# A change to a kernel

A Trainium2 kernel in raw Bass. Each change is traced through the code before it is run; then its result is given, and at the end why.

## The inputs

From the reference program:

~~~python
D_MODEL = 2048
BATCH = 1
SEQ = 256
DEPTH = 2
MIX_WIDTH = D_MODEL
EPS = 1e-6
BLOCK = 128
NEG = -1e30
SWA_WIDTH = MIX_WIDTH // 2
SWA_HEAD_DIM = 64
SWA_Q_HEADS = SWA_WIDTH // SWA_HEAD_DIM
SWA_KV_HEADS = 2
SWA_GROUP = SWA_Q_HEADS // SWA_KV_HEADS
WINDOW = 128
MLA_WIDTH = MIX_WIDTH - SWA_WIDTH
MLA_V_DIM = 128
MLA_HEADS = MLA_WIDTH // MLA_V_DIM
MLA_NOPE_DIM = 128
MLA_ROPE_DIM = 64
MLA_QK_DIM = MLA_NOPE_DIM + MLA_ROPE_DIM
Q_LORA_RANK = 384
KV_LORA_RANK = 256
ROPE_THETA = 10000.0
A_Q = SWA_Q_HEADS * SWA_HEAD_DIM
A_KV = SWA_KV_HEADS * SWA_HEAD_DIM
A_GATE = SWA_WIDTH
B_GATE = MLA_WIDTH
IN_WIDTH = A_Q + 2 * A_KV + A_GATE + Q_LORA_RANK + KV_LORA_RANK + MLA_ROPE_DIM + B_GATE
GRID_W = 64
CTX_LEN = 256
GLA_HEADS = 4
GLA_DK = 256
GLA_DV = 256
GLA_KEY_W = GLA_HEADS * GLA_DK
GLA_VAL_W = GLA_HEADS * GLA_DV
GLA_GATE_RANK = 16
GLA_TAU = 16.0
GLA_CHUNK = 64
CONV_W = D_MODEL // 2
CONV_K = 3
POOL_W = D_MODEL
POOL_WINDOWS = (2, 4, 8, 16)
LN_EPS = 1e-5
def setup_inputs(seed=0):
    out = dict(first_inputs(seed))
    for name, value in second_inputs(seed + 1).items():
        if name != "x":
            out[name + "_2"] = value
    return out
def setup_inputs(seed=0):
    import zlib
    import numpy as np
    out = dict(_drawn_inputs(seed))
    spreads = {}
    factors = {'attn_norm_g': 6.713,
     'swa_sinks': 3.79,
     'q_a_norm_g': 8.0,
     'kv_a_norm_g': 8.0,
     'final_norm_g': 2.761,
     'ctx_2': 6.278,
     'c_ctx_2': 8.0,
     'b_ada_2': 6.702,
     'w_gate_f_2': 8.0,
     'b_gate_f_2': 41.666,
     'w_gate_b_2': 8.0,
     'b_gate_b_2': 35.73,
     'gla_norm_w_2': 64.0,
     'pool_scale_2': 46.945}
    for name, (base, spread) in spreads.items():
        noise = np.random.default_rng([zlib.crc32(name.encode()), seed]).standard_normal(out[name].shape)
        drawn = base * np.exp(spread * noise) if base else spread * noise
        out[name] = jnp.asarray(drawn.astype(out[name].dtype))
    for name, factor in factors.items():
        out[name] = (out[name] * factor).astype(out[name].dtype)
    return out
~~~

## The kernel

This version passes the check below. Parts that the changes do not touch are left out, as marked.

~~~python
import concourse.bass as bass
from concourse import mybir
from contextlib import ExitStack
F32 = mybir.dt.float32
F32R = mybir.dt.float32r
ALU = mybir.AluOpType
ACT = mybir.ActivationFunctionType
AX = mybir.AxisListType
P = 128
TOK = 256
TT = TOK // P
D = 2048
KT = D // P
COLS = 512
# ... lines 15 to 17 left out
SLOTS = 8
RING = 4
SPLITS = 4
DEPTH = 2
# ... lines 22 to 27 left out
R_KV, R_Q, R_GATE, R_CONV = 4, 2, 2, 8
# ... lines 29 to 31 left out
R_LAT0 = R_CTX0 + R_KV
# ... lines 33 to 37 left out
N_LAYER = SLOTS * R_LAYER
GA, MIDQ, GB, MIDKV, OUTA, OUTB = 32, 48, 52, 68, 72, 88
G_GA, G_MIDQ, G_GB, G_MIDKV, G_OUTA, G_OUTB, G_LAYER = 4, 6, 9, 11, 15, 19, 23
G_BLOCK1 = DEPTH * G_LAYER
AH, AD = 16, 64
MH, MD, MR = 8, 128, 64
MLA_SCALE = float(MD + MR) ** -0.5
HEADS = AH + MH
GH, GD = 4, 256
# ... lines 47 to 68 left out
MOD_COLS = [0, 2, 4, 6, 8, 9, 10, 11, 12]
MOD_UNITS = 3
# ... lines 71 to 76 left out
        self.eng, self.sem, self.n, self.before = eng, sem, 0, 0
# ... lines 78 to 81 left out
def build(nc, A, out):
    ctx = ExitStack()
    with ctx:
        def sb(name, shape, dt=F32):
# ... lines 86 to 93 left out
        tailr = sb("tailr", [P, 2, COLS], F32R)
        xth = sb("xth", [P, KT, TOK], F32R)
        xtl = sb("xtl", [P, KT, TOK], F32R)
        X = sb("X", [P, TT, D])
        arena = sb("arena", [P, 15360])
        mstage = sb("mstage", [P, MOD_UNITS, 2 * COLS])
        macc = sb("macc", [P, 2, 2 * COLS])
        pa = sb("pa", [P, 2304])
        tab = sb("tab", [P, 1152])
        ident = sb("ident", [P, P])
# ... lines 104 to 110 left out
        lxh = sb("lxh", [P, 5, TOK], F32R)
        lxl = sb("lxl", [P, 5, TOK], F32R)
        rcnt = sb("rcnt", [P, 8])
        lcols = sb("lcols", [P, 2, KT])
        st = sb("st", [P, 64])
# ... lines 116 to 118 left out
        TP = [ps(f"TP{b}", [P, 2, TOK]) for b in range(2)]
        AB = [ps(f"AB{b}", [P, COLS]) for b in range(2)]
        def ar(a, *shape):
            n = 1
            for s in shape:
                n *= s
            v = arena[:, a:a + n]
            if len(shape) == 2:
                v = v.rearrange("p (a b) -> p a b", a=shape[0])
            elif len(shape) == 3:
                v = v.rearrange("p (a b c) -> p a b c", a=shape[0], b=shape[1])
            return v
# ... lines 131 to 143 left out
        Kf, Vf = (Xf[:, 2048 * k:2048 * k + 2048].rearrange("p (t n) -> p t n", t=TT) for k in range(2))
        masks, shifts = tab[:, 0:896], tab[:, 896:1152]
        Tb = [pa[:, 512 * b:512 * b + 512].rearrange("p (a b) -> p a b", a=2) for b in range(2)]
# ... lines 147 to 153 stand in the diff
            return head_tile(qnT, PROJ, 512, m)
        def kn(m):
            return head_tile(knT, KV, 0, m)
# ... lines 157 to 169 left out
        psum_free = sem("psum_free")
        tp_ready, xh_ready = sem("tp_ready"), sem("xh_ready")
# ... lines 172 to 180 left out
        m_full = [sem(f"mod_full{b}") for b in range(MOD_UNITS)]
        silu_c, mod_sum = sem("silu_c"), sem("mod_sum")
        mod_summed, mod_cols = sem("mod_summed"), sem("mod_cols")
        out_done = sem("out_done")
        made = {}
        def once(name):
            if name not in made:
                made[name] = sem(name)
            return made[name]
        R_G = R_LAT0 + R_KV + R_Q
        G_G = G_BLOCK1 + 2 * R_KV + R_Q
        BESIDE = 6
        HEAD_STEPS = BESIDE * SLOTS // GH
        START = HEAD_STEPS - SLOTS
        QK = [(ar(12288, 512), ar(12800, 512)), (pa[:, 0:512], pa[:, 512:1024])]
# ... lines 196 to 203 stand in the diff
            act.wait_ge(split_free, 8 * R + s + 1)
            nc.scalar.activation(wh[:, s % SPLITS].rearrange("p a b -> p (a b)"), stage[:, s % RING, :],
                                 ACT.Copy).then_inc(hi_ready, 1)
# ... lines 207 to 215 left out
        def split_lo(dve, R, s):
            dve.wait_ge(hi_ready, 8 * R + s + 1)
            nc.vector.tensor_tensor(wl[:, s % SPLITS].rearrange("p a b -> p (a b)"), stage[:, s % RING, :],
                                    wh[:, s % SPLITS].rearrange("p a b -> p (a b)").bitcast(F32),
                                    ALU.subtract).then_inc(lo_ready, 1)
        def group_done(eng, R):
            eng.wait_ge(split_free, SPLITS + 8 * R + 8)
        def turn_and_split(eng, split, R, turn, beside=lambda n: None):
# ... lines 224 to 229 left out
        def split_pairs(eng, split, R0, pairs, evac, final=False, turn=None, beside=lambda i, n: None):
            for i in range(pairs):
                R = R0 + 2 * i
                more = not (final and i == pairs - 1)
                if i and evac:
                    group_done(eng, R - 1)
                    evac(i - 1, 1)
                if i == 0 and turn:
                    turn_and_split(eng, split, R, turn, lambda n: beside(0, n))
                else:
                    for n in range(8):
                        split(eng, R + (n + 4) // SLOTS, (n + 4) % SLOTS)
                        beside(i, n)
                if evac:
                    group_done(eng, R)
                    evac(i, 0)
                for n in range(8, 16 if more else 12):
                    split(eng, R + (n + 4) // SLOTS, (n + 4) % SLOTS)
                    beside(i, n)
            if evac:
                group_done(eng, R0 + 2 * pairs - 1)
                evac(pairs - 1, 1)
        def products(dst, slot, k, kt, start, x=(xth, xtl), tiles=range(TT), width=COLS):
# ... lines 253 to 260 left out
        def slot_product(pe, R, s, b):
            pe.wait_ge(lo_ready, 8 * R + s + 1)
            for k in range(KPB):
                last = products(L[b], s % SPLITS, k, KPB * s + k, s == 0 and k == 0)
            last.then_inc(split_free, 1)
        def slot(pe, n, G, kt, start, x=(xth, xtl), width=COLS):
# ... lines 267 to 272 left out
        def last_slots(pe, n, G, kt, between=lambda: None):
# ... lines 274 to 288 left out
            return x[:, 4 * q:4 * q + 4, P * t:P * t + P]
        QUADS = [(0, 0), (1, 0), (0, 1), (1, 1)]
# ... lines 291 to 303 stand in the diff
                turn()
                if after:
                    after()
                group(0, 1)
                first = 1
            if pairs - first == 1:
                pair(first)
            elif pairs > first:
                with pe.Fori(first, pairs) as i:
                    pair(i)
        class Uses:
            def __init__(self):
                self.n, self.h = len(TURNS), len(HIGHS)
            def take(self):
                self.n += 1
                return TP[(self.n - 1) % 2], self.n
# ... lines 320 to 322 left out
        def bank_free(m):
            return tp_free[(m - 1) % 2]
        def turned(eng, m):
            eng.wait_ge(bank_free(m), (m + 1) // 2)
        def turn_in(pe, m, srcs, width=P):
            bank = TP[(m - 1) % 2]
# ... lines 329 to 336 left out
        def turn_hi(act, link, m, dst, scale=None, bias=None):
            bank, n = TP[(m - 1) % 2], dst.shape[1]
            act.wait_ge(tp_ready, m)
            src = bank
            if bias is not None:
                T = Tb[(m - 1) % 2]
# ... lines 343 to 352 left out
        def turn_lo(dve, m, h, hi, lo, scaled, scale=None):
# ... lines 354 to 364 left out
        def xt_pe(pe, u, src, step, ready=lambda m: None):
            uses = []
            def turn(m):
# ... lines 368 to 383 left out
        def xt_act(act, u, link, groups, scale=None, bias=None):
# ... lines 385 to 453 left out
        def mod_op(dve, l, i, o, both, half=0):
            n = o // 2 if both else o
            w = 1 - o % 2 if both else half
            unit = KT * (2 * l + i) + n
# ... lines 458 to 460 left out
            if n == 0:
                if i in (9, 10):
                    dve.wait_ge(once("gt_ready"), 2 if i == 9 else 4)
                else:
                    dve.wait_ge(mod_summed, 2 * l + i + 1 if i < 5 else i if i < 9 else 9)
                nc.vector.tensor_scalar(acc, block, col, None, ALU.mult).then_inc(mod_sum, 1)
            else:
                dve.wait_ge(mod_sum, mod_done(l, i) + o - (1 if both else 0))
                nc.vector.scalar_tensor_tensor(out=acc, in0=block, scalar=col, in1=acc, op0=ALU.mult,
                                               op1=ALU.add).then_inc(mod_sum, 1)
        def mod_columns(dve, n, c, scale, targets):
            dve.wait_ge(mod_summed, n + 2)
            for w, which, layer in targets:
                nc.vector.scalar_tensor_tensor(out=mcols[:, which, at(c, 8)], in0=AB[1][:, 384 + 8 * w:392 + 8 * w],
                                               scalar=1.0 if scale else 0.0,
                                               in1=bcols[:, layer].rearrange("p a b -> p (a b)")[:, at(c, 8)],
                                               op0=ALU.add, op1=ALU.add).then_inc(mod_cols, 1)
        @block.gpsimd
        def _(pool):
# ... lines 480 to 490 stand in the diff
                    if unit >= MOD_UNITS:
                        pool.wait_ge(mod_sum, done[unit - MOD_UNITS])
                    k = n % KPB
                    pool.dma_start(mstage[:, unit % MOD_UNITS, :].rearrange("p (c n) -> p c n", c=2),
                                   WM[n // KPB, :, 2 * cp:2 * cp + 2, COLS * k:COLS * k + COLS])\
                        .then_inc(m_full[unit % MOD_UNITS], 16)
                    done.append((done[-1] if done else 0) + (2 if both else 1))
        @block.scalar
        def _(act):
            link = Chain(act, act_link)
            u = Uses()
            act.dma_start(gcols[:], A["gcols"]).then_inc(once("gcols_loaded"), 16)
            act.dma_start(ident[:], A["ident"]).then_inc(ident_loaded, 16)
# ... lines 504 to 510 left out
            def turn_modulated(m, which):
                if m < SLOTS:
                    xt_act(act, u, link, ALL_KT[m:m + 1], scale=lambda kt: mcols[:, which, KT + kt:KT + kt + 1],
                           bias=lambda kt: mcols[:, which, kt:kt + 1])
            def turn(name, dst, scale=None, bias=None):
# ... lines 516 to 524 left out
            def attention_layer(l):
                N0, G0, H0, e0 = N_LAYER * l, G_LAYER * l, HEADS * l, 2 * l
# ... lines 527 to 544 left out
                def probs(h):
# ... lines 546 to 548 left out
                    for t in range(TT):
                        a, w = (0, 128) if t == 0 else (128, 256)
                        ins = nc.scalar.activation(pr[b][:, a:a + w], pr[b][:, a:a + w], ACT.Exp,
                                                   bias=ngm[:, 2 * b + t:2 * b + t + 1],
                                                   scale=1.0 if swa else MLA_SCALE,
                                                   accum_out=sums[:, 2 * b + t:2 * b + t + 1])
                    if swa:
                        ins = nc.scalar.activation(es[:, 2 * b:2 * b + 2], ngm[:, 2 * b:2 * b + 2], ACT.Exp,
                                                   bias=sinks[:, l, h:h + 1])
# ... lines 558 to 648 left out
                for n in range(18):
# ... lines 650 to 652 left out
                    if n == 2 and l == DEPTH - 1:
# ... lines 654 to 656 left out
                        act.dma_start(pa[:, 1024:1536], A["w_r"]).then_inc(once("wr_loaded"), 16)
# ... lines 658 to 661 left out
            act.dma_start(ar(12288, D), A["final_g"].partition_broadcast(P)).then_inc(once("row_loaded"), 16)
            act.dma_start(tab[:, :], A["gla_tab"]).then_inc(once("gla_tab"), 16)
            e = 2 * DEPTH
            def evac_to(base, pair, tile):
                def evac(i, b):
                    for t in range(TT):
# ... lines 668 to 677 stand in the diff
                if n < 8:
                    turn_x(DEPTH, n)
                if n == 10:
                    act.wait_ge(psum_free, G_BLOCK1 + 2)
                    stats_act_sum(act, [(X[:, t, :], ss[:, t:t + 1], D) for t in range(TT)], e, 4096)
                    stats_act_root(act, rstd, e)
# ... lines 684 to 690 stand in the diff
                    act.dma_start(A["x_kept"], X[:]).then_inc(once("x_kept"), 16)
# ... lines 692 to 697 stand in the diff
                    act.wait_ge(once("gate_w"), 64)
                    nc.scalar.activation(gate_split[c], gate_full[:, 512 * c:512 * c + 512], ACT.Copy)\
                        .then_inc(once("gate_hi"), 1)
# ... lines 701 to 706 left out
            def evac_kv(g):
# ... lines 708 to 711 left out
                ins.then_inc(psum_free, 1)
# ... lines 713 to 734 left out
            for m in range(16):
                n = 4 * (m // 8) + m % 4
                if m % 8 < 4:
# ... lines 738 to 740 left out
                    else:
                        act.wait_ge(once("la_ready"), 8)
                    nc.scalar.activation(E, AB[n % 2][:, :], ACT.Exp, scale=1.0 / 16).then_inc(once("e_ready"), 1)
                else:
                    act.wait_ge(once("state_ready"), n + 1)
                    nc.scalar.activation(ar(4096 + 512 * n, 512), AB[n % 2][:, :], ACT.Copy).then_inc(once("state_done"), 1)
# ... lines 747 to 750 left out
                act.dma_start(lcols[:, k, :], A[name][0, :].rearrange("(k p) -> p k", p=P),
                              allow_slow_non_contiguous=True).then_inc(once("ln_cols"), 16)
# ... lines 753 to 766 stand in the diff
                group_done(act, R_G + g)
                where, a = (arena, 2048 * (g // 2)) if g < 4 else (Xf, 0)
# ... lines 769 to 771 left out
                ins.then_inc(psum_free, 1)
            EVAC = {(0, 5): 0, (1, 1): 1, (2, 0): 2, (2, 5): 3, (3, 1): 4}
            assert START == 4 and len(LEVELS) + 1 == SLOTS
            for hd in range(GH):
# ... lines 776 to 810 stand in the diff
                act.wait_ge(once("go_ready"), hd + 1)
                nc.scalar.activation(ar(8192, TT, D)[:, :, GD * hd:GD * hd + GD],
                                     AB[1][:, :].rearrange("p (t n) -> p t n", t=TT), ACT.Copy)\
                    .then_inc(once("go_done"), 1)
            e = 2 * DEPTH + 1
            act.wait_ge(once("go_done"), GH)
# ... lines 817 to 819 left out
            act.dma_start(pa[:, 0:GD], A["gla_norm_w"][0, :].partition_broadcast(P)).then_inc(once("gla_w"), 16)
# ... lines 821 to 857 left out
            def turn_quad(q, t):
                m = u.take()[1]
                bank, T = quad(m)
                act.wait_ge(tp_ready, m)
                for j in range(4):
                    kt = 4 * q + j
                    ins = nc.scalar.activation(T[:, P * j:P * j + P], bank[:, P * j:P * j + P], ACT.Identity,
                                               scale=mcols[:, 2, KT + kt:KT + kt + 1], bias=mcols[:, 2, kt:kt + 1])
# ... lines 866 to 891 left out
            for n in range(4, 68):
# ... lines 893 to 897 left out
                if n % 8 == 3 and n > 8:
                    g = (n - 11) // 8
                    slots_done(act, ODD + n - 3)
                    for t in range(TT):
                        dst = (Z if g < 4 else gate)[:, t, COLS * (g % 4):COLS * (g % 4) + COLS]
# ... lines 903 to 918 left out
        def _(dve):
# ... lines 920 to 1138 left out
            def mod_next(k):
                i = len(MOD_BLOCK1) + k // KT
                mod_op(dve, 0, i, k % KT, False, half=i % 2)
            def mod_most(first, n):
                if n % 4 != 3:
                    mod_next(first + n - n // 4)
# ... lines 1145 to 1153 stand in the diff
                if k % 4 != 3:
                    mod_next(k - k // 4)
            for n in range(4, 36):
# ... lines 1157 to 1160 left out
                if n in (11, 12):
# ... lines 1162 to 1164 left out
                    nc.vector.scalar_tensor_tensor(out=X[:, t, :], in0=X[:, t, :], scalar=rstd[:, t:t + 1],
                                                   in1=ar(12288, D), op0=ALU.mult, op1=ALU.mult)\
                        .then_inc(once("x_final"), 1)
# ... lines 1168 to 1178 stand in the diff
                    dve.wait_ge(once("gate_hi"), c + 1)
                    low = gate_split[c][64:97, :]
                    nc.vector.tensor_tensor(low, gate_full[64:97, 512 * c:512 * c + 512], low.bitcast(F32), ALU.subtract)\
# ... lines 1182 to 1193 left out
            for k in range(4):
                lo()
                dve.wait_ge(once("ln_ready"), 2 * k + 2)
                dve.wait_ge(once("z_min"), 2 * k + 2)
                LA, LN = (ar(a, TT, D)[:, :, 512 * k:512 * k + 512] for a in (8192, 4096))
                nc.vector.tensor_tensor(LA, LA, LN, ALU.subtract).then_inc(once("la_ready"), 2)
# ... lines 1200 to 1207 left out
            for m in range(16):
# ... lines 1209 to 1216 left out
                split_step(dve, split_lo, R_LAT0, 18 + m)
                if m % 8 != 7:
                    mod_next(36 + m - m // 8)
            split_step(dve, split_lo, R_LAT0, 34)
# ... lines 1221 to 1237 stand in the diff
                for dst, sc in ((QT, GD ** -0.5), (KTt, 1.0)):
# ... lines 1239 to 1264 stand in the diff
                        nc.vector.copy_predicated(ATd, mk.to_broadcast([P, TT, P]), bank).then_inc(added, 1)
                    else:
                        nc.vector.tensor_copy(ATo, bank).then_inc(added, 1)
                for v, b in enumerate(LEVELS + [P, None]):
# ... lines 1269 to 1287 stand in the diff
                    if v:
                        masked(v - 1)
                    if b:
                        dve.wait_ge(once("sums_ready"), k + 2)
# ... lines 1292 to 1298 stand in the diff
            for k in range(64, 67):
                mod_next(k)
            stats_dve(dve, e, [(0, 8, GD)], ss8, rstd8, LN_EPS)
            Y = ar(8192, TT, D)
            def norm_y(k):
# ... lines 1304 to 1308 left out
                nc.vector.scalar_tensor_tensor(out=o, in0=o, scalar=rstd8[:, 4 * t + hd:4 * t + hd + 1],
                                               in1=pa[:, 0:GD], op0=ALU.mult, op1=ALU.mult).then_inc(once("y_normed"), 1)
# ... lines 1311 to 1336 left out
            def tap(c, k):
# ... lines 1338 to 1343 left out
                dst = a_x[:, :, cs] if k == 0 else Vf[:, :, cs] if k == 2 else centre
# ... lines 1345 to 1565 left out
        def _(pe):
# ... lines 1567 to 1576 left out
            def modulation_columns(l, i, halves):
                pe.wait_ge(mod_sum, mod_done(l, i + 1))
                if l or i:
                    pe.wait_ge(mod_cols, MOD_COLS[min(2 * l + i, 7)])
                for w in halves:
                    for j in range(8):
                        last = nc.tensor.matmul(AB[1][:, 384 + 8 * w + j:385 + 8 * w + j], macc[:, w, P * j:P * j + P],
                                                ones[:, 0:1], start=True, stop=True)
                last.then_inc(mod_summed, 1)
# ... lines 1586 to 1795 left out
            def modulation_gate(layer, half):
                pe.wait_ge(mod_sum, mod_done(0, (11 if layer else 8) + half))
                for c in (2 * half, 2 * half + 1):
                    if half:
                        pe.wait_ge(once("gt_done"), 4 * layer + c - 1)
                    nc.tensor.matmul(AB[c % 2][:, :], ones[:], macc[:, (c // 2 + 1 - layer) % 2, COLS * (c % 2):COLS * (c % 2) + COLS],
# ... lines 1802 to 1812 stand in the diff
                pe.wait_ge(once("gate_lo"), 4)
            for p in range(4 * SLOTS):
# ... lines 1815 to 1817 left out
                if g == 0:
                    turned(pe, TURN["x", DEPTH, m])
                slot(pe, 8 * R_CTX0 + p, G_BLOCK1 + g, KPB * m, m == 0)
# ... lines 1821 to 1827 stand in the diff
                        pe.wait_ge(once("x_final"), 2)
                    transposes(pe, u, [lambda t, kt=2 * m + j: X[:, t, kt * P:kt * P + P] for j in range(2)])
            low_rank_ready(1)
            def kv_step(n):
                g = n // SLOTS
                if n % SLOTS == 0:
                    pe.wait_ge(psum_free, G_BLOCK1 + R_KV + g + 1)
                slot_product(pe, R_LAT0 + g, n % SLOTS, g % 2)
            def log_gate(j):
                if j == 1:
                    pe.wait_ge(mod_cols, MOD_COLS[5])
# ... lines 1839 to 1841 left out
                nc.tensor.matmul(AB[j % 2][:, :], rt_split[:, P * t:P * t + P], gate_split[c], start=True, stop=True)\
                    .then_inc(once("z_ready"), 1)
# ... lines 1844 to 1856 left out
            for m in range(16):
# ... lines 1858 to 1870 left out
                else:
# ... lines 1872 to 1875 left out
                    for dc in range(2):
                        for t in range(TT):
                            last = nc.tensor.matmul(AB[n % 2][:, 256 * dc:256 * dc + 256],
                                                    KD[:, t, GD * hd + P * dc:GD * hd + P * dc + P],
                                                    V[:, t, GD * hd:GD * hd + GD], start=t == 0, stop=t == 1)
# ... lines 1881 to 1893 stand in the diff
                g = n // SLOTS
                if n % SLOTS == 0:
                    pe.wait_ge(psum_free, G_G + g + 1)
                slot_product(pe, R_G + g, n % SLOTS, g % 2)
            Q0, K0 = ar(8192, TT, D), Kf
# ... lines 1899 to 1934 stand in the diff
                ATd, ATo = (pa[:, a:a + 256].rearrange("p (j i) -> p j i", j=TT) for a in (1024, 1280))
                for t in range(TT):
                    o = AB[1][:, 256 * t:256 * t + 256]
# ... lines 1938 to 1943 left out
                    if t == 0:
                        pe.wait_ge(once("at_added"), k + 1)
                    last = nc.tensor.matmul(o, ATo[:, 1 - t, :], Vf[:, 1 - t, vs], start=False, stop=True)
                last.then_inc(once("go_ready"), 1)
# ... lines 1948 to 1990 left out
            WIN, Z = ar(8192, 3, TT, TOK), ar(0, TT, D)
# ... lines 1992 to 2127 left out
        stream.append(blocks(np.concatenate([ckv, ka, va, cq, kr, pad, qa, ga, gb], axis=1)))
# ... lines 2129 to 2132 left out
        mid.append(np.concatenate([groups[0][2], groups[1][2]], axis=1))
# ... lines 2134 to 2173 left out
~~~

## The check

Each version is built for the chip and then run in the instruction-level simulator with its race detector on. The run must end, and the outputs must be finite and agree with the reference within bounds. A version can fail by a data race, a semaphore race, a deadlock, NaN or inf, wrong values, a read of memory that it has not written, or a refusal by the build. The simulator fills memory that was never written with NaN and refuses most reads of bytes that still belong to an earlier tile.

## Change 1, to the kernel above

~~~diff
--- before.py
+++ after.py
@@ -147,7 +147,6 @@
         pr = [pa[:, 384 * b:384 * b + 384] for b in range(2)]
         pt = [pa[:, 768 + 384 * b:768 + 384 * b + 384] for b in range(2)]
         rt = [ar(8192 + 512 * b, 512).rearrange("p (t h r) -> p t h r", t=TT, h=8) for b in range(4)]
-        wrh, wrl = (x.rearrange("p a b -> p (a b)")[:, 0:512].rearrange("p (a b) -> p a b", a=KT) for x in (lxh, lxl))
         def head_tile(first, rest, base, m):
             return first[:, m, :] if m < 4 else rest[:, (m - 4) // 2, base + TOK * (m % 2):base + TOK * (m % 2) + TOK]
         def qn(m):
@@ -196,8 +195,29 @@
         GK = 3 * 32 + 2
         flat = [x.rearrange("p a b -> p (a b)") for x in (lxh, lxl)]
         rt_split = flat[0][0:GK, 512:768]
-        gate_split = [tailr[0:GK, 0, :], tailr[0:GK, 1, :], flat[0][0:GK, 768:1280], flat[1][0:GK, 512:1024]]
+        gate_split = [tailr[0:GK, 0, :], tailr[0:GK, 1, :], flat[0][0:GK, 768:1280], flat[0][0:GK, 0:512]]
+        wr = flat[1][:, 0:1024].rearrange("p (a b) -> p a b", a=KT)
+        rank = pa[0:32, 1536:1792]
         gate_full = arena[0:GK, 12288:14336]
+        P_PB, P_SF = 13312, 14848
+        PB_, SF = ar(P_PB, 512), ar(P_SF, 512)
+        sums_of = [arena[:, 12800:15360], macc[:].rearrange("p a b -> p (a b)")]
+        first_of = [1024, 0]
+        def decays(hd):
+            a = first_of[hd % 2]
+            return sums_of[hd % 2][:, a:a + 1024]
+        def halves(v, b):
+            return v.rearrange("p (n two b) -> p n two b", two=2, b=b)
+        def pair_from(v, first, stride):
+            a = min(first, v.shape[1] - 2 * stride)
+            return v[:, a:a + 2 * stride].rearrange("p (w x) -> p w x", w=2), first - a
+        def half_pair(v, first, stride, b):
+            v, a = pair_from(v, first, stride)
+            return v[:, :, a:a + 512].rearrange("p w (n two b) -> p w n two b", two=2, b=b)[:, :, :, 0, :]
+        def edge_pair(v, first, stride, b):
+            v, a = pair_from(v, first, stride)
+            return v[:, :, a:a + 513 - 2 * b:2 * b].rearrange("p w (n o) -> p w n o", o=1)\
+                .to_broadcast([P, 2, TOK // b, b])
         block = ctx.enter_context(nc.Block())
         def split_hi(act, R, s):
             act.wait_ge(full[s], 16 * R + 16)
@@ -291,13 +311,14 @@
         def split_step(eng, split, R, n):
             if n >= SPLITS:
                 split(eng, R + n // SLOTS, n % SLOTS)
-        def product_pairs(pe, R0, G0, pairs, turn=None, after=None):
+        def product_pairs(pe, R0, G0, pairs, turn=None, after=None, between=lambda: None):
             def group(i, b):
                 pe.wait_ge(psum_free, G0 + 2 * i + b + 1)
                 for s in range(SLOTS):
                     slot_product(pe, R0 + 2 * i + b, s, b)
             def pair(i):
                 group(i, 0)
+                between()
                 group(i, 1)
             first = 0
             if turn:
@@ -480,11 +501,31 @@
             nc.gpsimd.memset(ones[:], 1.0).then_inc(k_ready, 1)
             others = [(tab[:, 0:768], A["att_tab"]), (rope_t, A["rope"]), (bcols[:], A["bcols"]),
                       (sinks[:], A["sinks"].partition_broadcast(P)), (rcnt[:], A["rcnt"])]
+            def head_ready(hd):
+                if hd:
+                    pool.wait_ge(once("sums_ready"), 9 * hd)
+                else:
+                    pool.wait_ge(psum_free, G_BLOCK1 + 2 * R_KV + R_Q + 2)
+                nc.gpsimd.memset(SF, 0.0)
+                nc.gpsimd.memset(PB_, 0.0).then_inc(once("sums_ready"), 1)
+                if hd:
+                    pool.wait_ge(once("go_ready"), hd)
+                c = slice(GD * hd, GD * hd + GD)
+                tmp = pa[:, 1024:1536].rearrange("p (t n) -> p t n", t=TT)
+                nc.gpsimd.tensor_tensor(tmp, ar(8192, TT, D)[:, :, c], Kf[:, :, c], ALU.mult).then_inc(once("diagonal"), 1)
+                pool.wait_ge(once("diagonal_sum"), hd + 1)
+                for j in range(TT):
+                    ins = nc.gpsimd.tensor_scalar(pa[:, 1024 + P * j:1024 + P * j + P], ident[:], st[:, 54 + j:55 + j],
+                                                  2 * GD ** -0.5, ALU.mult, ALU.mult)
+                ins.then_inc(once("at_added"), 1)
             pool.wait_ge(full[3], 16)
             done = []
             for cp, both in MOD_SEQ:
                 for n in range(KT):
                     unit = len(done)
+                    if unit == 4 * KT + 64 + MOD_UNITS:
+                        for hd in range(GH):
+                            head_ready(hd)
                     if unit == MOD_UNITS:
                         for dst, src in others:
                             pool.dma_start(dst, src).then_inc(tables_loaded, 16)
@@ -668,10 +709,13 @@
                         ins = nc.scalar.activation(arena[:, at(base + pair * i + tile * t + 512 * b, 512)], L[b][:, t, :], ACT.Copy)
                     ins.then_inc(psum_free, 1)
                 return evac
+            def low_rank_part(n):
+                act.wait_ge(once("r_ready"), n)
+                nc.scalar.activation(rank, AB[1][32:64, 0:TOK], ACT.Copy).then_inc(once("r_part"), 1)
             def low_rank_high(n):
-                act.wait_ge(once("r_ready"), n)
+                act.wait_ge(once("r_sum"), n)
                 for a in (0, 64):
-                    ins = nc.scalar.activation(rt_split[a:a + 32, :], AB[1][0:32, 0:TOK], ACT.Copy)
+                    ins = nc.scalar.activation(rt_split[a:a + 32, :], rank, ACT.Copy)
                 ins.then_inc(once("r_high"), 1)
             evac_ctx = evac_to(0, 2048, 1024)
             for n in range(4, 36):
@@ -684,7 +728,7 @@
                 hi()
                 if n == 12:
                     act.wait_ge(once("wr_loaded"), 16)
-                    nc.scalar.activation(wrh[:], pa[:, 1024:1536].rearrange("p (a b) -> p a b", a=KT), ACT.Copy)\
+                    nc.scalar.activation(wr[:, :, 0:32], pa[:, 1024:1536].rearrange("p (a b) -> p a b", a=KT), ACT.Copy)\
                         .then_inc(once("wr_hi"), 1)
                 if n == 20:
                     act.wait_ge(once("x_final"), 2)
@@ -692,6 +736,8 @@
                     for a, b, c in ((0, 0, 32), (32, 0, 32), (64, 0, 33), (97, 32, 1)):
                         act.dma_start(gate_full[a:a + c, :], A["w_gate"][b:b + c, :]).then_inc(once("gate_w"), 16)
                 if n == 21:
+                    low_rank_part(1)
+                if n == 26:
                     low_rank_high(1)
                 if 24 <= n < 28:
                     c = n - 24
@@ -753,14 +799,34 @@
             split_step(act, split_hi, R_LAT0, 34)
             split_step(act, split_hi, R_LAT0, 35)
             evac_kv(3)
-            split_pairs(act, split_hi, R_LAT0 + R_KV, 1, evac_to(8192, 0, 2048))
-            low_rank_high(2)
+            z_uses = []
+            def decay_abs(hd):
+                act.wait_ge(mod_summed, 8)
+                z_uses.clear()
+                for d in range(2):
+                    bank, m = u.take()
+                    z_uses.append(m)
+                    act.wait_ge(tp_ready, m)
+                    ins = nc.scalar.activation(decays(hd)[:, 512 - 512 * d:1024 - 512 * d], bank.rearrange("p a b -> p (a b)"), ACT.Abs)
+                link(ins)
+            def decay_exp(hd):
+                link(nc.scalar.activation(decays(hd), decays(hd), ACT.Exp, scale=-1.0))
+            def decay_ln(hd):
+                nc.scalar.activation(decays(hd), decays(hd), ACT.Ln, bias=1.0).then_inc(once("ln_ready"), 2)
+            def beside_q(n):
+                if n == 8:
+                    low_rank_part(2)
+                if n == 10:
+                    low_rank_high(2)
+                if n == 13:
+                    decay_abs(0)
+                if n == 14:
+                    decay_exp(0)
+                if n == 15:
+                    decay_ln(0)
+            split_pairs(act, split_hi, R_LAT0 + R_KV, 1, evac_to(8192, 0, 2048), beside=lambda i, n: beside_q(n))
             EQ, EK = ar(8192 + 3072, 512), ar(8192 + 3584, 512)
             QM, KM = ar(12288, 512), ar(12800, 512)
-            PF, SF, SB_, PB_ = (ar(13312 + 512 * k, 512) for k in range(4))
-            def halves(v, b):
-                return v.rearrange("p (n two b) -> p n two b", two=2, b=b)
-            z0 = 8
             def act_exp(dst, src):
                 return nc.scalar.activation(dst, src, ACT.Exp, scale=1.0 / 16)
             def evac_beside(g):
@@ -776,35 +842,39 @@
                 u.n += 2
                 for n in (2, 3):
                     split_step(act, split_hi, R_G, HEAD_STEPS * hd + n)
-                T = ar(12288, 1024)
-                act.wait_ge(once("z_ready"), z0 + 2 * hd + 2)
-                act.wait_ge(once("la_ready"), z0 + 2 * hd)
-                for d in range(2):
-                    ins = nc.scalar.activation(T[:, 512 * d:512 * d + 512], AB[d][:, :], ACT.Abs)
-                link(ins)
-                link(nc.scalar.activation(T, T, ACT.Exp, scale=-1.0))
-                nc.scalar.activation(T, T, ACT.Ln, bias=1.0).then_inc(once("ln_ready"), 2)
+                act.wait_ge(once("diagonal"), hd + 1)
+                for j in range(TT):
+                    d = pa[:, 1024 + GD * j:1024 + GD * j + GD]
+                    ins = nc.scalar.activation(d, d, ACT.Copy, accum_out=st[:, 54 + j:55 + j])
+                ins.then_inc(once("diagonal_sum"), 1)
                 for n in (4, 5):
                     split_step(act, split_hi, R_G, HEAD_STEPS * hd + n)
                 for v, b in enumerate(LEVELS + [128]):
                     k = 9 * hd + v
                     act.wait_ge(once("sums_ready"), k + 1)
                     if v == 0:
-                        act.wait_ge(once("la_ready"), z0 + 2 * hd + 2)
+                        for m in z_uses:
+                            turned(act, m)
                     if k:
                         act.wait_ge(once("qk_scaled"), k)
-                    act_exp(halves(EQ, b)[:, :, 1, :], halves(PF, b)[:, :, 1, :])
-                    act_exp(halves(EQ, b)[:, :, 0, :], halves(SB_, b)[:, :, 0, :])
+                    act_exp(EQ.rearrange("p (n w b) -> p w n b", w=2, b=b),
+                            half_pair(sums_of[hd % 2], first_of[hd % 2], 512 + b, b))
                     act_exp(halves(EK, b)[:, :, 0, :], halves(SF, b)[:, :, 0, :])
                     act_exp(halves(EK, b)[:, :, 1, :], halves(PB_, b)[:, :, 1, :]).then_inc(once("exp_ready"), 1)
                     split_step(act, split_hi, R_G, HEAD_STEPS * hd + START + v + 2)
                     if (hd, v) in EVAC:
                         evac_beside(EVAC[hd, v])
+                    if hd + 1 < GH and v == 3:
+                        decay_abs(hd + 1)
+                    if hd + 1 < GH and v == 4:
+                        decay_exp(hd + 1)
                 k = 9 * hd + 8
                 act.wait_ge(once("sums_ready"), k + 1)
                 act.wait_ge(once("qk_scaled"), k)
-                act_exp(EQ, PF)
-                act_exp(EK, SB_).then_inc(once("exp_ready"), 1)
+                act_exp(EQ, decays(hd)[:, 512:1024])
+                act_exp(EK, decays(hd)[:, 0:512]).then_inc(once("exp_ready"), 1)
+                if hd + 1 < GH:
+                    decay_ln(hd + 1)
                 if hd == GH - 1:
                     split_step(act, split_hi, R_G, HEAD_STEPS * GH + 2)
                     split_step(act, split_hi, R_G, HEAD_STEPS * GH + 3)
@@ -1145,9 +1215,12 @@
             def mod_some(first, n):
                 if n % 2 == 0:
                     mod_next(first + n // 2)
+            def low_rank_sum(n):
+                dve.wait_ge(once("r_part"), n)
+                nc.vector.tensor_tensor(rank, AB[1][0:32, 0:TOK], rank, ALU.add).then_inc(once("r_sum"), 1)
             def gates_to_rows(n):
                 dve.wait_ge(once("r_high"), n)
-                nc.vector.tensor_tensor(rt_split[32:64, :], AB[1][0:32, 0:TOK], rt_split[0:32, :].bitcast(F32), ALU.subtract)\
+                nc.vector.tensor_tensor(rt_split[32:64, :], rank, rt_split[0:32, :].bitcast(F32), ALU.subtract)\
                     .then_inc(once("r_sb"), 1)
             e = 2 * DEPTH
             def mod_ctx(k):
@@ -1168,11 +1241,13 @@
                 lo()
                 if n == 12:
                     dve.wait_ge(once("wr_hi"), 1)
-                    nc.vector.tensor_tensor(wrl[:], pa[:, 1024:1536].rearrange("p (a b) -> p a b", a=KT),
-                                            wrh[:].bitcast(F32), ALU.subtract).then_inc(once("wr_ready"), 1)
+                    nc.vector.tensor_tensor(wr[:, :, 32:64], pa[:, 1024:1536].rearrange("p (a b) -> p a b", a=KT),
+                                            wr[:, :, 0:32].bitcast(F32), ALU.subtract).then_inc(once("wr_ready"), 1)
                     for a in (0, P):
                         nc.vector.tensor_copy(rt_split[96:GK, a:a + P], ones[96:GK, :])
-                if n == 22:
+                if n == 23:
+                    low_rank_sum(1)
+                if n == 28:
                     gates_to_rows(1)
                 if 24 <= n < 28:
                     c = n - 24
@@ -1221,17 +1296,28 @@
             mod_next(50)
             split_step(dve, split_lo, R_LAT0, 35)
             mod_next(51)
-            split_pairs(dve, split_lo, R_LAT0 + R_KV, 1, None, beside=lambda i, n: mod_most(52, n))
-            gates_to_rows(2)
-            mod_columns(dve, 6, 0, False, [(0, 2, 1)])
+            def decay_logs(hd):
+                dve.wait_ge(once("ln_ready"), 8 + 2 * hd + 2)
+                for d in range(2):
+                    bank, m = u.take()
+                    dst = decays(hd)[:, 512 - 512 * d:1024 - 512 * d]
+                    nc.vector.scalar_tensor_tensor(out=dst, in0=bank.rearrange("p a b -> p (a b)"), scalar=0.0, in1=dst,
+                                                   op0=ALU.min, op1=ALU.subtract).then_inc(bank_free(m), 1)
+            def beside_q(n):
+                mod_most(52, n)
+                if n == 4:
+                    mod_columns(dve, 6, 0, False, [(0, 2, 1)])
+                if n == 9:
+                    low_rank_sum(2)
+                if n == 11:
+                    gates_to_rows(2)
+            split_pairs(dve, split_lo, R_LAT0 + R_KV, 1, None, beside=lambda i, n: beside_q(n))
+            decay_logs(0)
             QT, KTt = ar(8192 + 1024, 512), ar(8192 + 1536, 512)
             EQ, EK = ar(8192 + 3072, 512), ar(8192 + 3584, 512)
             QM = QK[0][0]
-            PF, SF, SB_, PB_ = (ar(13312 + 512 * k, 512) for k in range(4))
             ATd, ATo = (pa[:, a:a + 256].rearrange("p (j i) -> p j i", j=TT) for a in (1024, 1280))
             added = once("at_added")
-            def halves(v, b):
-                return v.rearrange("p (n two b) -> p n two b", two=2, b=b)
             for hd in range(GH):
                 for n in (2, 3):
                     split_step(dve, split_lo, R_G, HEAD_STEPS * hd + n)
@@ -1239,26 +1325,17 @@
                     bank, m = u.take()
                     dve.wait_ge(tp_ready, m)
                     nc.vector.tensor_scalar(dst, bank.rearrange("p a b -> p (a b)"), sc, None, ALU.mult).then_inc(bank_free(m), 1)
-                nc.vector.memset(SF, 0.0)
-                nc.vector.memset(PB_, 0.0).then_inc(once("sums_ready"), 1)
-                for d, dst in ((0, PF), (1, SB_)):
-                    n = 8 + 2 * hd + d
-                    dve.wait_ge(once("ln_ready"), 8 + 2 * hd + 2)
-                    nc.vector.scalar_tensor_tensor(out=dst, in0=AB[d][:, :], scalar=0.0, in1=QK[0][d],
-                                                   op0=ALU.min, op1=ALU.subtract).then_inc(once("la_ready"), 1)
                 for n in (4, 5):
                     split_step(dve, split_lo, R_G, HEAD_STEPS * hd + n)
-                dve.wait_ge(once("la_ready"), 8 + 2 * hd + 2)
+                for m in (u.n - 1, u.n):
+                    turned(dve, m)
                 dve.wait_ge(once("sums_ready"), 9 * hd + 1)
-                dve.wait_ge(once("lv_ready"), 9 * hd + 1)
-                for j in range(TT):
-                    ins = nc.vector.scalar_tensor_tensor(out=ATd[:, j, :], in0=AB[0][:, P * j:P * j + P], scalar=2.0,
-                                                         in1=ident[:], op0=ALU.mult, op1=ALU.mult)
-                ins.then_inc(added, 1)
+                if hd:
+                    dve.wait_ge(once("go_ready"), hd)
                 def masked(v):
                     k = 9 * hd + v
                     bank = AB[(v + 1) % 2][:, 0:256].rearrange("p (j i) -> p j i", j=TT)
-                    dve.wait_ge(once("lv_ready"), k + 2)
+                    dve.wait_ge(once("lv_ready"), 8 * hd + v + 1)
                     dve.wait_ge(added, k + 1)
                     if v < len(LEVELS):
                         mk = masks[:, P * v:P * v + P].bitcast(mybir.dt.uint32).rearrange("p (a n) -> p a n", a=1)
@@ -1269,19 +1346,17 @@
                     k = 9 * hd + v
                     dve.wait_ge(once("exp_ready"), k + 1)
                     qm, km = QK[v % 2]
-                    if b:
-                        pf, sf, sb_, pb = (halves(x, b) for x in (PF, SF, SB_, PB_))
-                        shape = [P, TOK // b, b]
+                    run, first = sums_of[hd % 2], first_of[hd % 2]
                     if b and b < P:
-                        nc.vector.tensor_tensor(sf[:, :, 0, :], sf[:, :, 0, :], pf[:, :, 1, b - 1:b].to_broadcast(shape), ALU.add)
-                        nc.vector.tensor_tensor(pb[:, :, 1, :], pb[:, :, 1, :], sb_[:, :, 0, 0:1].to_broadcast(shape), ALU.add)\
+                        outer = half_pair(arena, P_PB + b, P_SF - P_PB - b, b)
+                        nc.vector.tensor_tensor(outer, outer, edge_pair(run, first, 511 + 2 * b, b), ALU.add)\
                             .then_inc(once("outer_sums"), 1)
                     nc.vector.tensor_tensor(qm, QT, EQ, ALU.mult)
                     nc.vector.tensor_tensor(km, KTt if b else QT, EK, ALU.mult).then_inc(once("qk_scaled"), 1)
                     if b:
                         dve.wait_ge(once("outer_sums"), 7 * hd + min(v, 6) + 1)
-                        nc.vector.tensor_tensor(pf[:, :, 1, :], pf[:, :, 1, :], pf[:, :, 0, b - 1:b].to_broadcast(shape), ALU.add)
-                        nc.vector.tensor_tensor(sb_[:, :, 0, :], sb_[:, :, 0, :], sb_[:, :, 1, 0:1].to_broadcast(shape), ALU.add)\
+                        inner = half_pair(run, first, 512 + b, b)
+                        nc.vector.tensor_tensor(inner, inner, edge_pair(run, first + b, 511, b), ALU.add)\
                             .then_inc(once("sums_ready"), 1)
                         if v < 6:
                             split_step(dve, split_lo, R_G, HEAD_STEPS * hd + START + v + 2)
@@ -1292,7 +1367,7 @@
                 for n in (12, 13):
                     split_step(dve, split_lo, R_G, HEAD_STEPS * hd + n)
                 if hd + 1 < GH:
-                    dve.wait_ge(once("go_done"), hd + 1)
+                    decay_logs(hd + 1)
             e = 2 * DEPTH + 1
             split_step(dve, split_lo, R_G, HEAD_STEPS * GH + 2)
             split_step(dve, split_lo, R_G, HEAD_STEPS * GH + 3)
@@ -1802,11 +1877,10 @@
                                      start=True, stop=True).then_inc(once("gt_ready"), 1)
             def low_rank(n):
                 pe.wait_ge(once("wr_ready"), 1)
-                o = AB[1][0:32, 0:TOK]
+                o = AB[1][0:64, 0:TOK]
                 for kt in range(KT):
-                    nc.tensor.matmul(o, wrh[:, kt, :], xth[:, kt, :], start=kt == 0, stop=False)
-                    nc.tensor.matmul(o, wrl[:, kt, :], xth[:, kt, :], start=False, stop=False)
-                    last = nc.tensor.matmul(o, wrh[:, kt, :], xtl[:, kt, :], start=False, stop=kt == KT - 1)
+                    nc.tensor.matmul(o, wr[:, kt, :], xth[:, kt, :], start=kt == 0, stop=False)
+                    last = nc.tensor.matmul(o, wr[:, kt, :], xtl[:, kt, :], start=False, stop=kt == KT - 1)
                 last.then_inc(once("r_ready"), 1)
             def low_rank_ready(n):
                 pe.wait_ge(once("r_sb"), n)
@@ -1821,7 +1895,7 @@
                 if p == 15:
                     low_rank(1)
                 if p == 25:
-                    pe.wait_ge(once("r_sb"), 1)
+                    pe.wait_ge(once("r_sum"), 1)
                     modulation_columns(0, 4, (0,))
                 if g == 3:
                     if m == 0:
@@ -1881,13 +1955,30 @@
                     last.then_inc(once("state_ready"), 1)
                 kv_step(16 + m)
             pe.wait_ge(once("state_done"), 8)
-            product_pairs(pe, R_LAT0 + R_KV, G_BLOCK1 + 2 * R_KV, 1)
-            low_rank(2)
-            low_rank_ready(2)
-            modulation_columns(0, 6, (0,))
-            pe.wait_ge(mod_cols, MOD_COLS[7])
+            def head_gates(hd):
+                for d in range(2):
+                    bank, m = u.take()
+                    turned(pe, m - 2)
+                    z = bank.rearrange("p a b -> p (a b)")
+                    for dc in range(2):
+                        a = GD * (hd % 2) + P * dc
+                        last = nc.tensor.matmul(z[:, 256 * dc:256 * dc + 256], gate_split[2 * d + hd // 2][:, a:a + P],
+                                                rt_split[:, :], start=True, stop=True)
+                    last.then_inc(tp_ready, 1)
+            for n in range(2 * SLOTS):
+                g = n // SLOTS
+                if n % SLOTS == 0:
+                    pe.wait_ge(psum_free, G_BLOCK1 + 2 * R_KV + g + 1)
+                slot_product(pe, R_LAT0 + R_KV + g, n % SLOTS, g)
+                if n == 2:
+                    modulation_columns(0, 6, (0,))
+                if n == 7:
+                    pe.wait_ge(mod_cols, MOD_COLS[7])
+                    low_rank(2)
+                if n == 12:
+                    low_rank_ready(2)
+                    head_gates(0)
             pe.wait_ge(psum_free, G_BLOCK1 + 2 * R_KV + R_Q + 2)
-            QT, KTt = ar(8192 + 1024, 2, TOK), ar(8192 + 1536, 2, TOK)
             QKv = [[x.rearrange("p (a b) -> p a b", a=2) for x in pair] for pair in QK]
             S = ar(4096, 8, 512)
             def gate_step(n):
@@ -1899,36 +1990,28 @@
             for hd in range(GH):
                 for src in (Q0, K0):
                     transposes(pe, u, [lambda t, a=GD * hd + P * dc, src=src: src[:, t, a:a + P] for dc in range(2)])
+                gate_step(HEAD_STEPS * hd)
+                gate_step(HEAD_STEPS * hd + 1)
+                gate_step(HEAD_STEPS * hd + 2)
+                gate_step(HEAD_STEPS * hd + 3)
                 if hd:
                     pe.wait_ge(once("go_done"), hd)
-                for d in range(2):
-                    for dc in range(2):
-                        a = GD * (hd % 2) + P * dc
-                        last = nc.tensor.matmul(AB[d][:, 256 * dc:256 * dc + 256], gate_split[2 * d + hd // 2][:, a:a + P],
-                                                rt_split[:, :], start=True, stop=True)
-                    last.then_inc(once("z_ready"), 1)
-                gate_step(HEAD_STEPS * hd)
-                gate_step(HEAD_STEPS * hd + 1)
-                turned(pe, u.n - 1)
-                turned(pe, u.n)
-                pe.wait_ge(once("la_ready"), 8 + 2 * hd + 2)
-                for v in range(-1, 8):
+                for v in range(8):
                     bank = AB[(v + 1) % 2]
                     k = 9 * hd + v
-                    if v >= 0:
-                        pe.wait_ge(once("qk_scaled"), k + 1)
-                        if v >= 1:
-                            pe.wait_ge(once("at_added"), k)
-                    qs, ks = (QT, KTt) if v < 0 else QKv[v % 2]
+                    pe.wait_ge(once("qk_scaled"), k + 1)
+                    if v >= 1:
+                        pe.wait_ge(once("at_added"), k)
+                    qs, ks = QKv[v % 2]
                     for j in range(TT):
                         i = 1 - j if v == 7 else j
                         for dc in range(2):
                             last = nc.tensor.matmul(bank[:, P * j:P * j + P], ks[:, dc, P * j:P * j + P],
                                                     qs[:, dc, P * i:P * i + P], start=dc == 0, stop=dc == 1)
                     last.then_inc(once("lv_ready"), 1)
-                    n = HEAD_STEPS * hd + START + v
-                    for n in ([n - 1, n] if v < 0 else [n]):
-                        gate_step(n)
+                    gate_step(HEAD_STEPS * hd + START + v)
+                    if hd + 1 < GH and v == 1:
+                        head_gates(hd + 1)
                 k = 9 * hd + 8
                 pe.wait_ge(once("qk_scaled"), k + 1)
                 pe.wait_ge(once("at_added"), k)
~~~

### Trace

**Step 1. The diff, in order.**
- Layout: `wrh`/`wrl` go. `wr` is lxl 0:1024 as [P,16,64], `gate_split[3]` is lxh 0:512, and `rank` is pa[0:32, 1536:1792]. Even heads keep decay sums in arena 13824:14848, odd heads in macc 0:1024. Paired-view helpers are added.
- `product_pairs` gains an unused hook.
- Pool gets `head_ready`: memsets of SF/PB_, the q·k diagonal, and increments of `sums_ready`, `diagonal`, `at_added`.
- ACT: `low_rank_part`/`low_rank_high`; decays in TP banks through `decay_abs/exp/ln`; diagonal sum into st[54:56]; a paired exp.
- DVE: `low_rank_sum`, `decay_logs`, paired sums, `lv_ready` at 8 per head, go_done wait replaced by go_ready.
- PE: 64-row low rank, `head_gates`, q products unrolled, eight levels instead of nine.

**Step 2. Low rank, first use.** `wr[:, :, 0:32]` is written by ACT and 32:64 by DVE after `wr_hi`; PE waits `wr_ready`. Output AB[1][0:64, 0:256] holds high products in rows 0:32 and low products in 32:64, for xth and xtl. ACT copies 32:64 to `rank`, DVE adds 0:32, so the sum is the old one plus lo·lo. The DVE add has one PSUM input, and the subtraction in `gates_to_rows` has both SBUF inputs starting at partition 0. Does `modulation_columns` at p=25 hit AB[1] while it is read? It waits `r_sum` 1, which follows `r_part`; `low_rank_high` then reads only `rank`. DVE n=23 needs product 19, already issued by p=25. Ordered.

**Step 3. Moved storage.** `gate_split[3]` in lxh 0:512 is beside rt_split (512:768) and `gate_split[2]` (768:1280). `wr` ends at 1024 of lxl's 1280. Low rank 2 still finds `wr` whole, since nothing printed writes lxl afterwards. Other users of pa 1536:1792 and st 54:56 would be in left-out lines.

**Step 4. The q phase as a cycle question.** Split j needs product j-4.
- PE after product 2 runs `modulation_columns(0, 6)`. Its column sums end with k=47, and the m loop already reached k=50. mod_summed becomes 8.
- DVE n=4 (split 8, needs product 4) waits mod_summed 8 and gives mod_cols 11.
- PE after product 7 takes that, then low_rank(2).
- ACT n=8 (split 12, needs product 8) copies; DVE n=9 adds; ACT n=10 makes the high part; DVE n=11 (split 15, needs product 11) gives r_sb 2.
- PE after product 12 takes r_sb 2 and runs head_gates(0).
- ACT n=13 (split 17, needs product 13) reads the banks; n=15 gives ln_ready 10, the value `decay_logs(0)` wants.
Every wait points backward, so no cycle.

**Step 5. TP use numbers.** PE takes z0, QK0, z1 (after v=1), QK1. ACT takes 2 in decay_abs(0), `u.n += 2` in head 0, then decay_abs(1) at v=3. DVE takes decay_logs(0), QT/KTt, decay_logs(1). All reach 16 over four heads. Each z bank goes PE (`tp_ready`), ACT Abs, `ln_ready`, DVE, `bank_free`, so the two readers never meet in one bank, the collision that the Trainium skill's PSUM page describes. head_gates(1) needs QK0 released, which DVE did before the levels. The transposes of head 1 need decay_logs(1); that needs ACT's ln after level 8 and split 13, which needs product 9, given at v=5.

**Step 6. Gate steps.** PE does 0..3 before the levels and 4..11 at v=0..7. Head 1 does 12..15: DVE splits 12,13 end head 0, and 14,15 open head 1 before QT. ACT split 13 at v=7 needs product 9, and 14,15 need 10,11. At head 3 the pattern is the same, with splits capped by the printed tail steps 50,51.

**Step 7. Paired views, b=1.** Arena run is 2560 wide, first 1024. Inner target: w0 at 1024 step 2 (SB even), w1 at 1024+513 (PF odd). Edges from 1025 with stride 511: SB odd [0], and 1536 = PF even last. The slice takes 511 columns of a 511-wide row. Outer: start min(13313, 15360-3070=12290), offset 1023, width 1535, and 1023+512 fits exactly; addresses 13313 (PB odd) and 14848 (SF even). Edge stride 513 gives SB even [0] and PF odd last. At b=64 the outer start is min(13376, 12416), offset 960, row 1472, an exact fit again. At b=128 the inner stride 640 gives PF odd at 512+128, and two edges by step 256. In macc, first 0, the largest touched column is 1023.
Three free dims per operand: the Trainium skill's page on scalar operands names the tensor_tensor layout as three 3-D patterns, and its SBUF page carries partitions in a separate channel count. The operands fit. Reads and writes within each instruction are disjoint elements.

**Step 8. macc as scratch.** Is anything live there? i=6 used half 0 and was read by the 8th mod_summed; `decay_abs` waits for 8. i=7 sits in half 1, 1024:2048, untouched. i=8 restarts half 0 at `mod_next(64)`, after the head loop, where DVE has waited exp_ready for level 8 of head 3. Closed.

**Step 9. Pool.** unit 131 is reached after unit 130 needed k=63, finished at DVE n=14. k=64..66 are the three already buffered units, so DVE needs no further DMA during the heads. sums_ready: one pool plus eight DVE increments, 9 per head; the pool waits 9*hd, after the last exp of SF/PB. Head 0 waits the q evacuation, after which Q and Kf are complete. The increments cannot mix: DVE's next waits on 9*hd+1 through exp_ready.
at_added: pool gives 9*hd+1 after go_ready hd, then eight from masked. tmp in pa 1024:1536 covers ATd and ATo, both free after go_ready; ACT sums in place and the pool rewrites ATd, with zeros off the diagonal. The value 2·GD^-0.5·q·k equals the old 2·QT·KTt. ATo is filled by level 7. Kf is overwritten by EVAC 4 at (3,1), after ACT already waited `diagonal` 4. Q column hd is overwritten after go_ready, which at_added precedes.

**Step 10. Removed waits.** `lv_ready` 8*hd+v+1 matches eight increments. The v=0 level writes AB[1] after go_done; v=1 writes AB[0], last read by masked(7), which PE awaited at at_added 9*hd+9. QK[0] at v=0 was read by the output matmuls; DVE waits go_ready hd. The new QT write waits tp_ready from transposes behind those matmuls, hence behind the old qk_scaled. decays(2) reuses the arena at head 1, v=3, after head 0's exps and sums.

**Step 11. Weighing.** No printed line yields a fault. The riskiest new access is odd heads' decay sums in macc half 0, closed by `act.wait_ge(mod_summed, 8)` and by mod_next(64) standing after the final exp_ready wait. What remains is doubt over left-out users of st 54:56 and pa 1536:1792, and over the builder's view of the four-axis operands. The forecast is that the version passes.

Verdict before the run: it passes the check (chance of passing: 82 in 100).

### Result

The version passed the check. It also gave the right result on a Trainium2 chip.

## Why change 1 passed

A near version failed with a data race:

~~~text
RaceCondition: Single-core race (core 0)
READ(arena) without proper synchronization with prior op WRITE(arena) which is DVE instruction #1103, but this READ is only synchronized with DVE instructions through #1102.
Prior Instruction I-5968 : DVE TensorScalarPtr wait:S[tp_ready]>=135 out=[dt.float32@arena_set+9216:[[15360, 128], [1, 512]]] in=[dt.float32@TP0_set:[[512, 128], [1, 512]], 0.0625] op0=AluOpType.mult reverse0=False op1=AluOpType.bypass reverse1=False apply_transpose=False is_tensor_scalar_addr=False is_scalar_tensor_tensor=False is_tensor_tensor_scan=False negate_second_output=False  update:S[tp_free0]++1
[cut]
~~~

From that version to this one:

~~~diff
--- before.py
+++ after.py
@@ -1328,5 +1328,5 @@
                 for n in (4, 5):
                     split_step(dve, split_lo, R_G, HEAD_STEPS * hd + n)
-                for m in (u.n - 3, u.n - 2):
+                for m in (u.n - 1, u.n):
                     turned(dve, m)
                 dve.wait_ge(once("sums_ready"), 9 * hd + 1)
~~~

As before the change, DVE copies Q and K out of the TP banks into `QT` and `KTt`, releasing each with `.then_inc(bank_free(m), 1)`. DVE itself soon reads both in `nc.vector.tensor_tensor(qm, QT, EQ, ALU.mult)` and the `km` product. The old waits on `la_ready` and `lv_ready` after the copies went, and the first `sums_ready` increment of each head moved with the memsets from DVE to Pool. What orders the new reads is `for m in (u.n - 1, u.n): turned(dve, m)`, because the last two `u.take()` calls were those copies.

The near version waits for `u.n - 3` and `u.n - 2`, the two decay banks. The message's write is at arena 9216 = 8192+1024, scaled by 0.0625 = 256^-0.5, from TP0 with `tp_ready` >= 135: the `QT` copy of use 135. `KTt` is then use 136. `turned` asks for (m+1)//2, so the right wait is `tp_free0` >= 68 and `tp_free1` >= 68, while the near version asks only 67 on each. The message says the reader is ordered through DVE #1102, one short of #1103. The reader is cut; likely it is the `qm` product.

The deciding rule stands in the message and in the Trainium skill's VectorE page: program order on VectorE does not make a read after write safe.

The trace in hindsight. The forecast was right. Steps 5, 9 and 10 carried it by counting uses, units and waits. None of them examined DVE's own read of `QT` and `KTt` after the copies, or the `turned(dve, m)` lines that order it. Step 10 followed only the write's `tp_ready`, so the risk shown by the near version stayed open.

Step 4 is false in "the m loop already reached k=50": `mod_next(36 + m - m // 8)` ends at 36+14-1 = 49, and `mod_next(50)` follows the loop. Its conclusion stands, since 47 is passed either way. Step 7 is false in "Reads and writes within each instruction are disjoint elements": the paired sums run in place, as in `nc.vector.tensor_tensor(outer, outer, edge_pair(run, first, 511 + 2 * b, b), ALU.add)`, and only the edge operand is disjoint from the output. Each output element is its own first input, so that step's conclusion stands too.

Steps 3, 4 and 8 leaned on left-out lines for other users of the scratch and for `mod_done`. The result settles the doubts over `st` 54:56, `pa` 1536:1792 and the builder's acceptance of the paired views.

To carry over. When a bank-release semaphore also orders an engine's read of its own copy, work out which use numbers the wait names at that point in the take order, and check that its value includes the copy being read.
